# A change to a kernel

A Trainium2 kernel in Tile. Each change is traced through the code before it is run; then its result is given, and at the end why.

## The inputs

From the reference program:

~~~python
D_MODEL = 1024
BATCH = 1
SEQ = 1024
DEPTH = 1
N_META = 16
CHUNK = 128
META_PAD = CHUNK - N_META
RET_HEADS = 4
RET_DK = 128
RET_DV = 256
ATT_HEADS = 8
ATT_GROUPS = 2
ATT_HD = 128
WINDOW = 128
ROPE_THETA = 10000.0
EPS = 1e-6
NEG_INF = -1e30
RET_QK = RET_HEADS * RET_DK
RET_V = RET_HEADS * RET_DV
ATT_Q = ATT_HEADS * ATT_HD
ATT_KV = ATT_GROUPS * ATT_HD
IN_SPLIT = (RET_QK, RET_QK, RET_V, RET_V, ATT_Q, ATT_KV, ATT_KV, ATT_Q, D_MODEL, D_MODEL)
D_IN = 2 * RET_QK + 2 * RET_V + 2 * ATT_Q + 2 * ATT_KV + 2 * D_MODEL
kernel_name = "hybrid_retention_swa_encoder_block"
_drawn_inputs = setup_inputs
def setup_inputs(seed: int = 0) -> dict:
    key = jax.random.key(seed)
    ks = jax.random.split(key, 12)
    f32 = jnp.float32
    nrm = jax.random.normal
    base_decay = jnp.log(2.0 ** (5.0 + jnp.arange(RET_HEADS, dtype=f32)) - 1.0)
    return {
        "x": nrm(ks[0], (BATCH, SEQ, D_MODEL), f32),
        "meta_tokens": nrm(ks[1], (N_META, D_MODEL), f32),
        "pre_norm_w": 1.0 + 0.02 * nrm(ks[2], (DEPTH, D_MODEL), f32),
        "w_in": nrm(ks[3], (DEPTH, D_MODEL, D_IN), f32) * D_MODEL ** -0.5,
        "ret_decay_fwd": base_decay[None] + 0.1 * nrm(ks[4], (DEPTH, RET_HEADS), f32),
        "ret_decay_bwd": base_decay[None] + 0.1 * nrm(ks[5], (DEPTH, RET_HEADS), f32),
        "ret_norm_w": 1.0 + 0.02 * nrm(ks[6], (DEPTH, RET_V), f32),
        "w_ret_branch": nrm(ks[7], (DEPTH, RET_V, D_MODEL), f32) * RET_V ** -0.5,
        "attn_sink": 0.5 * nrm(ks[8], (DEPTH, ATT_HEADS), f32),
        "w_attn_branch": nrm(ks[9], (DEPTH, ATT_Q, D_MODEL), f32) * ATT_Q ** -0.5,
        "w_out": nrm(ks[10], (DEPTH, D_MODEL, D_MODEL), f32) * D_MODEL ** -0.5,
        "post_norm_w": 1.0 + 0.02 * nrm(ks[11], (DEPTH, D_MODEL), f32),
    }
def setup_inputs(seed=0):
    import zlib
    import numpy as np
    out = dict(_drawn_inputs(seed))
    spreads = {}
    factors = {}
    for name, (base, spread) in spreads.items():
        noise = np.random.default_rng([zlib.crc32(name.encode()), seed]).standard_normal(out[name].shape)
        drawn = base * np.exp(spread * noise) if base else spread * noise
        out[name] = __import__('jax').numpy.asarray(drawn.astype(out[name].dtype))
    for name, factor in factors.items():
        out[name] = (out[name] * factor).astype(out[name].dtype)
    return out
~~~

## The kernel

This version passes the check below. Parts that the changes do not touch are left out, as marked.

~~~python
from contextlib import ExitStack
import concourse.bass as bass
import concourse.tile as tile
from concourse import mybir
from concourse._compat import with_exitstack
F32 = mybir.dt.float32
R = mybir.dt.float32r
AF = mybir.ActivationFunctionType
ALU = mybir.AluOpType
D = 1024
SEQ = 1024
NM = 16
T = NM + SEQ
P = 128
KT = D // P
NB = SEQ // P
NH = 4
EPS = 1e-6
SCALE = 128 ** -0.5
PIECES = [(0, 272), (272, 528), (528, 784), (784, 1040)]
HALVES = [(16, 528), (528, 1040)]
MW = 416
LEFT = 48
FILL = (9, 9, 7, 7, 7, 7, 6, 6), (7,) * 8, (7, 6, 6, 6, 6, 6, 6, 5), (5, 5, 5, 5, 5, 5, 8)
PRE = {u: (2, 3) if u > 5 else (2,) for u in range(2, 14)}
U_QK, U_V, U_G = 0, 4, 8
U_AK, U_AV, U_AQ, U_AG = 12, 13, 14, 18
U_GR, U_GA = 22, 26
def cols(c):
    return (0, NM) if c == 0 else (NM + P * (c - 1), NM + P * c)
@with_exitstack
def block_kernel(ctx: ExitStack, tc: tile.TileContext, x0, xT, x, meta, w_in, w_rb, w_ab, w_out, post_w,
                 rope, tab, out):
    nc = tc.nc
    PSUM = bass.MemoryType.PSUM
    keep = ctx.enter_context(tc.tile_pool(name="keep", bufs=1))
    edge = ctx.enter_context(tc.tile_pool(name="edge", bufs=1, side="right"))
    w_stack = ExitStack()
    wp = w_stack.enter_context(tc.tile_pool(name="wp", bufs=1, side="right"))
    ps = ctx.enter_context(tc.tile_pool(name="ps", bufs=1, reuse_waits="tile", space=PSUM))
    dram = ctx.enter_context(tc.tile_pool(name="dram", bufs=1, space=bass.MemoryType.DRAM))
    banks = {"pj": 3, "p1": 2, "p2": 2, "p3": 1}
    def bank(tag, name):
        return ps.tile([P, 512], F32, tag=tag, bufs=banks[tag], name=name)
    pj, p1, p2, p3 = ((lambda name, tag=tag: bank(tag, name)) for tag in banks)
    oTr_d = dram.tile([KT, P, SEQ], F32, tag="oTr", name="oTr_d")
    oTa_d = dram.tile([KT, P, SEQ], F32, tag="oTa", name="oTa_d")
    rows_d = dram.tile([T], F32, tag="rows", name="rows_d")
    mx_d = dram.tile([KT, P, SEQ], F32, tag="mx", name="mx_d")
    tg_d = dram.tile([2 * KT, P, SEQ], F32, tag="tg", name="tg_d")
    e_d = {(u, p): dram.tile([P, 512], F32, tag=f"e{u}{p}", name=f"e{u}_{p}") for u in PRE for p in PRE[u]}
    xs_d = [dram.tile([4, P, 2, 512], F32, tag=f"xs{i}", name=f"xs{i}") for i in range(2)]
    pre_d = {n: [dram.tile([P, 4, 512], F32, tag=f"pre{n}{s}", name=f"pre{n}{s}") for s in range(2)]
             for n in ("T1", "T2", "T3", "T4")}
    latest = []
    def mm3(o, ah, al, bh, bl, first, last, free_group=False):
        kw = {"skip_group_check": True} if free_group else {}
        nc.tensor.matmul(o, ah, bh, start=first, stop=False, **kw)
        nc.tensor.matmul(o, al, bh, start=False, stop=False, **kw)
        latest[:] = [nc.tensor.matmul(o, ah, bl, start=False, stop=last, **kw).ins]
        return latest[0]
    def follow(*ins):
        st = ExitStack()
        for i in ins:
            st.enter_context(tc.issue_after(i))
        return st
    def pool_hi(o, i):
        return nc.gpsimd.tensor_scalar(o, i, 1.0, 1.0, op0=ALU.mult, op1=ALU.mult).ins
    def dve_lo(o, i, hi):
        return nc.vector.tensor_tensor(o, i, hi.bitcast(F32), ALU.subtract).ins
    vec = keep.tile([P, 2 * KT], F32, name="vec")
    nsink = edge.tile([P, 24], F32, name="nsink")[:, 0:4]
    dtab = keep.tile([P, 28], F32, name="dtab")
    rcol = keep.tile([P, 9], F32, name="rcol")
    rbc = keep.tile([P, T], F32, name="rbc")
    rnw = keep.tile([P, KT], F32, name="rnw")
    mhalf = keep.tile([P, 40], F32, name="mhalf")
    nc.vector.memset(mhalf, -0.5)
    def fetch_w(src, u):
        raw = [keep.tile([P, 4, 256], F32, tag="wr", bufs=2, name=f"wr{u}_{s}") for s in range(2)]
        for s, t in enumerate(raw):
            asked[:] = [nc.sync.dma_start(t, src[u, :, 4 * s:4 * s + 4, :]).ins]
        return raw
    asked = []
    def halves_w(u):
        hi, lo = [], []
        def split(t, act):
            h, l = (wp.tile([P, 4, 256], R, tag=f"w{x}", bufs=4, name=f"w{x}{u}_{len(hi)}") for x in "hl")
            if act:
                nc.scalar.copy(h, t)
            else:
                pool_hi(h, t)
            hi.append(h)
            lo.append(l)
            return dve_lo(l, t, h)
        return split, ((lambda k, a, b: hi[k // 4][:, k % 4, a:b]), (lambda k, a, b: lo[k // 4][:, k % 4, a:b]))
    def load_w(src, u, act=False):
        split, w = halves_w(u)
        for t in fetch_w(src, u):
            split(t, act)
        return w
    big = [keep.tile([P, KT, LEFT + T], R, name=f"big{s}") for s in range(2)]
    xh, xl = ([b[:, k, LEFT:LEFT + T] for k in range(KT)] for b in big)
    def proj(w, m0, a, b, name):
        wh, wl = w
        t = pj(name)
        for k in range(KT):
            mm3(t[:, 0:b - a], wh(k, m0, m0 + P), wl(k, m0, m0 + P), xh[k][:, a:b], xl[k][:, a:b],
                k == 0, k == KT - 1, True)
            if k < KT - 1:
                yield
        return t
    xm = wp.tile([P, KT, 32 + NM], R, name="xm")
    nc.vector.memset(xm.bitcast(F32), 0.0)
    def pack_meta():
        for i in range(2):
            for s in range(2):
                t = nc.vector.tensor_copy(xm[:, 4 * i:4 * i + 4, 32 * s:32 * s + NM],
                                          big[s][:, 4 * i:4 * i + 4, LEFT:LEFT + NM].bitcast(F32))
        return t.ins
# ... lines 121 to 137 left out
    ra = ra_stack.enter_context(tc.tile_pool(name="ra", bufs=1, reuse_waits="tile"))
    ident = ra.tile([P, P], F32, name="ident")
    cr = ra.tile([P, T], F32, name="cr")
    sr = ra.tile([P, T], F32, name="sr")
    def rope_late(t, a, b, o, nm):
        n = b - a
        m = ra.tile([P, 512], F32, tag="m", bufs=4, name=f"m_{nm}")
        nc.vector.tensor_tensor(m[:, 0:n], t[:, 0:n], sr[:, a:b], ALU.mult)
        nc.vector.tensor_tensor(o[:, 0:n], t[:, 0:n], cr[:, a:b], ALU.mult)
        for r in (0, 64):
            nc.gpsimd.dma_start(o[64 - r:128 - r, 0:n], m[r:r + 64, 0:n], accum_op=ALU.add)
    def rope_evac(t, a, b, o, nm):
        n = b - a
        m1, m2 = (ra.tile([P, 512], F32, tag="m", bufs=4, name=f"m{i}_{nm}") for i in (1, 2))
        nc.vector.tensor_tensor(m1[:, 0:n], t[:, 0:n], cr[:, a:b], ALU.mult)
        nc.vector.tensor_tensor(m2[64:128, 0:n], t[0:64, 0:n], sr[0:64, a:b], ALU.mult)
        rot = nc.vector.tensor_tensor(m2[0:64, 0:n], t[64:128, 0:n], sr[64:128, a:b], ALU.mult).ins
        nc.gpsimd.tensor_tensor(o[:, 0:n], m1[:, 0:n], m2[:, 0:n], ALU.add)
        return rot
    DT = ra.tile([P, NH, P], F32, name="DT")
    tabt = ra.tile([P, MW], F32, tag="tb", bufs=1, name="tabt")
    warm = ra.tile([P, 1], F32, name="warm")
    lg = ra.tile([P, 8], F32, name="lg")
    sumsq, ms, r2 = (ra.tile([P, 9], F32, name=n) for n in ("sumsq", "ms", "r2"))
    qd = ra.tile([P, 2 * NH, NB], F32, name="qd")
    kdr = ra.tile([P, 2 * NH, 9], F32, name="kdr")
    ra.tile([P, 56], F32, name="space_ra")
    nc.vector.memset(warm, 0.0)
    def exponentials(dect):
        v = nc.vector
        v.memset(ecst, 2.718281828459045)
        v.tensor_scalar(neg, dect, -1.0, None, op0=ALU.mult)
        v.tensor_scalar(lg, dect, 0.0, None, op0=ALU.min)
        return v.tensor_tensor(na, dect, neg, ALU.min).ins
    def decays():
        v = nc.vector
        v.tensor_scalar(e2, e, 2.0, None, op0=ALU.add)
        v.reciprocal(e2, e2)
        v.tensor_tensor(s_, e, e2, ALU.mult)
        v.tensor_tensor(ss, s_, s_, ALU.mult)
        return v.tensor_scalar(acc, ss, 1.0 / 17, None, op0=ALU.mult).ins
    def decay_series(js):
        for j in js:
            t = nc.vector.scalar_tensor_tensor(acc, acc, 1.0 / j, ss, op0=ALU.add, op1=ALU.mult)
        return t.ins
    def decay_exponents(idx):
        v = nc.vector
        v.scalar_tensor_tensor(acc, acc, 1.0, s_, op0=ALU.add, op1=ALU.mult)
        v.scalar_tensor_tensor(lg, acc, -2.0, lg, op0=ALU.mult, op1=ALU.add)
        v.tensor_tensor(ex[:, 0:16].rearrange("p (a b c) -> p a b c", a=2, b=2),
                        lg.rearrange("p (b c) -> p b c", b=2).unsqueeze(1).to_broadcast([P, 2, 2, 4]),
                        idx[:, 0:4].rearrange("p (a b) -> p a b", a=2).unsqueeze(3).to_broadcast([P, 2, 2, 4]), ALU.mult)
        v.tensor_scalar(ex[:, 16:20], lg[:, 0:4], idx[:, 4:5], None, op0=ALU.mult)
        return v.tensor_scalar(ex[:, 20:28], lg, float(P), None, op0=ALU.mult).ins
    def decay_columns():
        nc.gpsimd.tensor_tensor(dtab, ecst, ex, ALU.pow)
    def decay_table(hs):
        for h in hs:
            t = ra.tile([P, P], F32, tag="rw", bufs=3, name=f"dd{h}")
            nc.vector.tensor_scalar(t, tabt[:, 2 * P:3 * P], lg[:, 4 + h:5 + h], None, op0=ALU.mult)
            nc.vector.scalar_tensor_tensor(t, tabt[:, P:2 * P], lg[:, h:h + 1], t, op0=ALU.mult, op1=ALU.add)
            nc.scalar.activation(DT[:, h], t, AF.Exp)
    qk = {}
    def evac_qk0(*pieces):
        if 0 not in qk:
            qk[0] = [], ra.tile([P, 4, 272], F32, tag="kp", bufs=2, name="kr0")
        q, kt = qk[0]
        for i in pieces:
# ... lines 206 to 208 left out
            else:
                o = ra.tile([P, 512], F32, tag="q", bufs=6, name=f"qr0_{i}")
# ... lines 211 to 213 left out
    with tc.tile_pool(name="setup", bufs=1, reuse_waits="tile") as st:
        neg, na, e, e2, s_, ss, acc = (st.tile([P, 8], F32, name=n) for n in (
            "neg", "na", "e", "e2", "s_", "ss", "acc"))
        ecst, ex = (st.tile([P, 32], F32, name=n)[:, 0:28] for n in ("ecst", "ex"))
        head = st.tile([P, 40 + T], F32, name="head")
        dect, idx = head[:, 16:24], head[:, 24:29]
        xr = [head[:, 40:]] + [st.tile([P, T], F32, tag="xr", bufs=KT - 1, name=f"xr{k}") for k in range(1, KT)]
        wt = [], []
        raws = []
        for i in range(2):
            raws.append(keep.tile([P, 4, 256], F32, tag="wr", bufs=2, name=f"wr0_{i}"))
            for j, lst in enumerate(wt):
                lst.append(wp.tile([P, 4, 256], R, tag="wl" if j else "wh", bufs=4, name=f"w0_{i}_{j}"))
        wp.tile([P, 16], F32, name="space_w")
        def w0_part(k0, k1):
            v = tuple(t[k0 // 4][:, k0 % 4:k0 % 4 + k1 - k0] for t in (raws, wt[0], wt[1]))
            nc.sync.dma_start(v[0], w_in[U_QK, :, k0:k1, :])
            if k0 == 4:
                nc.scalar.copy(v[1], v[0])
            else:
                raised[k0] = pool_hi(v[1], v[0])
            return lambda: dve_lo(v[2], v[0], v[1])
        raised = {}
        nc.scalar.dma_start(head[:, 0:568], x0[:, 0:568])
# ... lines 238 to 250 left out
        nc.sync.dma_start(tabt[:, 0:3 * P], tab[:, MW:])
        w0 = tuple((lambda k, a, b, l=l: l[k // 4][:, k % 4, a:b]) for l in wt)
        idle = pj("idle")
        zeros = xm.rearrange("p k e -> p (k e)")
# ... lines 255 to 258 left out
        def qk0_mm(k):
            for m0, a, b, o in outs:
                mm3(o[:, 0:b - a], w0[0](k, m0, m0 + P), w0[1](k, m0, m0 + P), xh[k][:, a:b], xl[k][:, a:b],
                    k == 0, k == KT - 1)
        between = {1: lambda: third(), 2: decays, 3: lambda: fifth(), 4: lambda: decay_series((15, 13, 11, 9)),
                   5: lambda: decay_series((7, 5, 3)), 6: lambda: decay_exponents(idx)}
        done = None
        for k in range(KT):
# ... lines 267 to 296 left out
        for c in range(9):
            a, b = cols(c)
            t = st.tile([P, D if c < 7 else T], F32, tag="xn" if c < 7 else "xr", bufs=7 if c < 7 else KT - 1,
# ... lines 300 to 308 left out
        vmeta0 = ra.tile([P, 272], F32, tag="ak", bufs=2, name="vmeta0")[0:NM, 0:256]
        first = [projT(wv0, 0, "pv0_0", vmeta0), projT(wv0, 1, "pv0_1"), projT(wv0, 2, "pv0_2")]
    ra.tile([P, 32], F32, name="space_q")
# ... lines 312 to 325 left out
    def load_mask():
        mask.append(ra.tile([P, MW], F32, tag="tb", bufs=1, name="mask"))
        nc.sync.dma_start(mask[0], tab[:, 0:MW])
    def row_factors():
        nc.sync.dma_start(rows_d[0:NM].unsqueeze(1), rcol[0:NM, 0:1])
        nc.sync.dma_start(rows_d[NM:T].rearrange("(c p) -> p c", p=P), rcol[:, 1:9])
        nc.sync.dma_start(rbc, rows_d.partition_broadcast(P))
    def turn_factors(a, b):
        for t in (cr, sr):
            nc.vector.tensor_tensor(t[:, a:b], t[:, a:b], rbc[:, a:b], ALU.mult)
    def kd_(i, c, n):
        return kdr[0:n, i, c:c + 1]
    def qdf(h, c):
        return qd[:, h, c - 1:c]
    def qdb(h, c):
        return qd[:, NH + h, c - 1:c]
    def cdf(h):
        return dtab[:, 20 + h:21 + h]
    def cdb(h):
        return dtab[:, 24 + h:25 + h]
    va_stack = ExitStack()
    va = va_stack.enter_context(tc.tile_pool(name="va", bufs=1, reuse_waits="tile"))
    vah = va.tile([P, NB, 256], R, name="vah")
    vm = va.tile([P, 256], R, name="vm")
    vmt = va.tile([NM, 256], F32, name="vmt")
    r_stack = ExitStack()
    rp = r_stack.enter_context(tc.tile_pool(name="rp", bufs=1, reuse_waits="tile"))
    rp.tile([P, 48], F32, name="space_v")
    def space(name, n):
        if name not in spaces:
            spaces.append(name)
            rp.tile([P, n], F32, name=name)
    spaces = []
    def gen_qk(h):
        w = load_w(w_in, U_QK + h)
        q, kt = [], ra.tile([P, 4, 272], F32, tag="kp", bufs=2, name=f"kr{h}")
        qk[h] = (q, kt)
        for i, (a, b) in enumerate(PIECES):
            t = yield from proj(w, P, a, b, f"pk{h}_{i}")
            rope_late(t, a, b, kt[:, i], f"k{h}_{i}")
            yield
        for i, (a, b) in enumerate(HALVES):
            t = yield from proj(w, 0, a, b, f"pq{h}_{i}")
            o = ra.tile([P, 512], F32, tag="q", bufs=6, name=f"qr{h}_{i}")
# ... lines 370 to 373 left out
    def retention(h, fill, begin=lambda: None):
# ... lines 375 to 379 left out
        vmeta = rp.tile([NM, 256], F32, tag="vmeta", bufs=2, name=f"vmeta{h}")
# ... lines 381 to 383 left out
        def qs(ts, c):
            return ts[(c - 1) // 4][:, P * ((c - 1) % 4):P * ((c - 1) % 4) + P]
        def ksl(c):
            if c == 0:
                return kt[:, 0, 0:NM]
            i = (c - 1) // 2
            o = P * ((c - 1) % 2) + (NM if i == 0 else 0)
            return kt[:, i, o:o + P]
        def stage1(c):
            n = NM if c == 0 else P
            pv = first.pop(0) if first else projT(wv, c, f"pv{h}_{c}", vmeta)
            vh = rp.tile([P, 256], R, tag="vh", bufs=4, name=f"vh{h}_{c}")
            vl = rp.tile([P, 256], R, tag="vl", bufs=4, name=f"vl{h}_{c}")
# ... lines 397 to 404 left out
            for d in ("f", "b"):
# ... lines 406 to 410 left out
                a = rp.tile([P, P], R, tag="kh" + d, bufs=2, name=f"kh{d}{h}_{c}")
                b = rp.tile([P, P], R, tag="kl" + d, bufs=2, name=f"kl{d}{h}_{c}")
# ... lines 413 to 417 left out
            if c > 0:
                sd = rp.tile([P, P], F32, tag="sd", bufs=3, name=f"sd{h}_{c}")
                a = rp.tile([P, P], R, tag="sh", bufs=3, name=f"sh{h}_{c}")
                b = rp.tile([P, P], R, tag="sl", bufs=3, name=f"sl{h}_{c}")
# ... lines 422 to 426 left out
        def split_state(sr_, nm):
            space("space_S", 48)
            a = rp.tile([P, 256], R, tag="Sh", bufs=2, name=f"Sh{nm}")
            b = rp.tile([P, 256], R, tag="Sl", bufs=2, name=f"Sl{nm}")
            state["S"] = pool_hi(a, sr_)
            dve_lo(b, sr_, a)
            return a, b
        def stage2(c):
# ... lines 435 to 445 left out
            if "f" in kd:
                a, b = kd["f"]
                mm3(pk[:, 0:256], a[0:n], b[0:n], vh[0:n], vl[0:n], True, True)
                new = rp.tile([P, 256], F32, tag="S", bufs=2, name=f"Sf{h}_{c}")
# ... lines 450 to 462 left out
        kvb = [None] + [rp.tile([P, 256], F32, tag="kvb", bufs=NB - 1, name=f"kvb{h}_{c}") for c in range(1, NB)]
        op = [rp.tile([P, 256], F32, tag="op", bufs=NB, name=f"op{h}_{c}") for c in range(NB)]
        for i in range(2):
            qh.append(rp.tile([P, 512], R, tag="qh", bufs=2, name=f"qh{h}_{i}"))
            ql.append(rp.tile([P, 512], R, tag="ql", bufs=2, name=f"ql{h}_{i}"))
# ... lines 468 to 496 left out
        def finish(c):
# ... lines 498 to 501 left out
            if c % 2 == 0:
                ost[0] = rp.tile([P, 2, 256], F32, tag="ost", bufs=2, name=f"ost{h}_{c}")
# ... lines 504 to 510 left out
        for c in range(NB, 0, -1):
            o = op[c - 1]
            if c > 1:
                nxt = kvb[c - 1]
                if c < NB:
                    nxt = rp.tile([P, 256], F32, tag="S", bufs=2, name=f"Sb{h}_{c}")
# ... lines 517 to 524 left out
            bs = rp.tile([P, 6], F32, tag="bs", bufs=2, name=f"bs{h}_{c}")
            mv = rp.tile([P, 2], F32, tag="mv", bufs=2, name=f"mv{h}_{c}")
            rs = rp.tile([P, 1], F32, tag="rs", bufs=2, name=f"rs{h}_{c}")
            nc.vector.bn_stats(bs, o)
            nc.vector.bn_aggr(mv, bs)
            near = nc.vector.tensor_scalar(rs, mv[:, 1:2], EPS, None, op0=ALU.add).ins
            nc.gpsimd.tensor_tensor(rs, rs, mhalf[:, 0:1], ALU.pow)
            state["n", c] = lambda o=o, mv=mv, rs=rs: nc.vector.tensor_scalar(o, o, mv[:, 0:1], rs, op0=ALU.subtract,
                                                                              op1=ALU.mult)
            if c < NB:
                with tc.issue_after(near):
                    state["n", c + 1]()
            if c < 8:
# ... lines 538 to 545 left out
        state["n", 1]()
        pend.extend([lambda: finish(2), lambda: finish(1)])
    def filler(gens):
        def it():
            for g in gens:
                yield from g
        i = it()
        def fill(n=1):
            for _ in range(n):
                next(i, None)
        def drain():
            for _ in i:
                pass
        return fill, drain
    aq, aqs, wq = {}, {}, {}
    def split_q(hp, e_, i):
        o = aq[hp][e_, i].rearrange("p (t q) -> p t q", q=64)
        if (hp, i) not in aqs:
            aqs[hp, i] = [aw.tile([P, 1024], R, tag=f"aq{t}", bufs=2, name=f"aq{t}{hp}_{i}") for t in "hl"], set()
            if len(aqs) == 1:
                aw.tile([P, 48], F32, name="space_aq")
        h, l = (t.rearrange("p (t e q) -> p t e q", e=2, q=64)[:, :, e_] for t in aqs[hp, i][0])
        nc.scalar.copy(h, o)
        dve_lo(l, o, h)
        aqs[hp, i][1].add(e_)
    def fetch_aq(hp):
        raw = fetch_w(w_in, U_AQ + hp)
        split, wq[hp] = halves_w(U_AQ + hp)
        begun["q", hp] = lambda s: split(raw[s], True)
    def fetch_ak():
        raw = fetch_w(w_in, U_AK)
        split, w_ = halves_w(U_AK)
        wak.append(w_)
        begun["k", 1] = lambda s: split(raw[s], True)
    def half_w(which, i, s):
        begun[which, i](s)
    begun = {}
    def gen_aq(hp, i, es=(0, 1)):
        if not i:
            if hp not in wq:
                wq[hp] = load_w(w_in, U_AQ + hp)
            aq[hp] = {}
        a, b = HALVES[i]
        for e_ in es:
            t = yield from proj(wq[hp], P * e_, a, b, f"paq{hp}_{i}{e_}")
            o = ra.tile([P, 512], F32, tag="q", bufs=6, name=f"aq{hp}_{i}{e_}")
            rope_late(t, a, b, o, f"aq{hp}_{i}{e_}")
            aq[hp][e_, i] = o
            yield
# ... lines 595 to 597 left out
    def keys(g, i):
        if not i:
            kT[g] = [ra.tile([P, 4, 272], R, tag="kp", bufs=2, name=f"kT{s}{g}") for s in "hl"]
        kh, kl = kT[g]
        o = rotated_k.pop((g, i))
        s = NM if i == 0 else 0
        nc.scalar.copy(kh[:, i, 0:256], o[:, s:s + 256])
        dve_lo(kl[:, i, 0:256], o[:, s:s + 256], kh[:, i, 0:256])
        if i == 0:
            for j in range(4):
                nc.scalar.copy(kh[:, j, 256:272], o[:, 0:NM])
                dve_lo(kl[:, j, 256:272], o[:, 0:NM], kh[:, j, 256:272])
    def gen_ak(g, pieces_=range(4)):
        if not wak:
            wak.append(load_w(w_in, U_AK))
        for i in pieces_:
            a, b = PIECES[i]
            t = yield from proj(wak[0], P * g, a, b, f"pak{g}_{i}")
            o = rotated_k[g, i] = ra.tile([P, 272], F32, tag="ak", bufs=2, name=f"akr{g}_{i}")
            rope_late(t, a, b, o, f"ak{g}_{i}")
            if not g and i:
                keys(g, i - 1)
            yield
    def last_keys():
        keys(0, 3)
        return
        yield
    SUMS = ("T1", (0, 0), (0, 1), (0, 0)), ("T3", (0, 1), (1, 1), (0, 1)), ("T2", (1, 1), (1, 1), (0, 0)), (
        "T4", (1, 0), (1, 0), (1, 1))
    def sum_fetch(q):
        k, c = q // 2, slice(256 * (q % 2), 256 * (q % 2) + 256)
        for i in range(2):
            xsum[i] = t = ap.tile([P, 2, 256], F32, tag="xs", bufs=2, name=f"xs{i}{q}")
            nc.sync.dma_start(t, xT[4 * i + k, :, NM:T].rearrange("p (j t) -> p j t", j=2)[:, :, c])
    def sum_row(q, part):
        k, c = q // 2, slice(256 * (q % 2), 256 * (q % 2) + 256)
        if not part:
            for i, t in xsum.items():
                nc.scalar.activation(t, t, AF.Copy, scale=vec[:, 4 * i + k:4 * i + k + 1])
        x = {(i, j): t[:, j] for i, t in xsum.items() for j in range(2)}
        for _, o, a, b in SUMS[2 * part:2 * part + 2]:
            nc.vector.tensor_tensor(x[o], x[a], x[b], ALU.subtract)
        if part:
            for i, t in xsum.items():
                last["xs"] = nc.sync.dma_start(xs_d[i][k][:, :, c], t).ins
    xsum = {}
    def pre_load(k, src):
        w[k] = {}
        for i, j in ((0, 0), (0, 1), (1, 1), (1, 0)):
            w[k][i, j] = t = stage(f"w{i}{j}{k}", 1)
            src(t, 4 * i + k, j)
    def pre_split(k, i, behind):
        n, o, a, b = SUMS[i]
        x = w[k]
        with tc.issue_after(behind):
            nc.vector.tensor_tensor(x[o], x[a], x[b], ALU.subtract)
        h, l = (stage(f"w{n}{k}{e_}", s, R) for s, e_ in enumerate("hl"))
        nc.scalar.copy(h, x[o])
        nc.sync.dma_start(pre_d[n][0][:, k], h.bitcast(F32))
        dve_lo(l, x[o], h)
        nc.sync.dma_start(pre_d[n][1][:, k], l.bitcast(F32))
        if n == "T4":
            del w[k]
    w, near = {}, []
    gates = [U_G + u for u in range(4)] + [U_AG + u for u in range(4)] + [U_GR + u for u in range(8)]
    def pre_fetch(u):
        n = P * len(PRE[u])
        raw = [keep.tile([P, 4, 256], F32, tag="wr", bufs=2, name=f"we{u}_{j}") for j in range(len(PRE[u]))]
        for j, t in enumerate(reversed(raw)):
            nc.sync.dma_start(t[:, :, 0:n], w_in[gates[u], :, 4 - 4 * j:8 - 4 * j, 0:n])
        fetched_w[u] = raw
    def pre_sums(u, only=range(3)):
        raw, n = fetched_w[u], P * len(PRE[u])
        t = raw[-1]
        if n > P:
            v = t[:, :, P:n]
            for i in only:
                a, b, op = ((raw[0][:, :, P:n], v, ALU.add), (v, raw[0][:, :, 0:P], ALU.subtract),
                            (t[:, :, 0:P], v, ALU.subtract))[i]
                nc.vector.tensor_tensor(v, a, b, op)
    def pre_sum(u, i):
        pre_sums(u, (i,))
    def pre_parts(u):
        t, n = fetched_w.pop(u)[-1], P * len(PRE[u])
        h = wp.tile([P, 4, 256], R, tag="wh", bufs=4, name=f"weh{u}")[:, :, 0:n]
        l = wp.tile([P, 4, 256], R, tag="wl", bufs=4, name=f"wel{u}")[:, :, 0:n]
        nc.scalar.copy(h, t[:, :, 0:n])
        dve_lo(l, t[:, :, 0:n], h)
        parts[u] = h, l
    def gen_pre(u):
# ... lines 688 to 693 left out
        for p in PRE[u]:
# ... lines 695 to 701 left out
            o = ra.tile([P, 512], F32, tag="m", bufs=4, name=f"e{u}_{p}")
# ... lines 703 to 705 left out
    def hooked(gens, at):
        n = 0
        for g in gens:
            for _ in g:
                with follow(*marks("exp", "sum", "lo", "hi")):
                    for f, *a in at.get(n, ()):
                        f(*a)
                n += 1
                yield
    def pieces(gen, n):
        for _ in range(n):
            yield next(gen)
    def all_pre():
        for u in PRE:
            yield from gen_pre(u)
    pre, fetched_w, parts = all_pre(), {}, {}
    softmax, last = [], {}
    def marks(*names):
        return [last[m] for m in names if m in last]
# ... lines 725 to 729 left out
    def begin_head(h):
        works = ([gen_qk(h + 1), pieces(pre, (4, 4, 8)[h])] if h < 3 else
                 [gen_ak(0), pieces(pre, 8), last_keys(), gen_aq(0, 0)])
        fill, drain = filler(works)
        drains.append(drain)
        heads.append(retention(h, fill, (lambda: begin_head(h + 1)) if h < 3 else lambda: None))
        next(heads[h])
    with tc.issue_after(normed):
# ... lines 738 to 744 left out
    val = [ra.tile([P, 512], R, tag="q", bufs=6, name=f"val{b}") for b in range(NB // 2)]
    nc.vector.memset(vm.bitcast(F32), 0.0)
    def low_value(b):
        return val[b // 2][:, 256 * (b % 2):256 * (b % 2) + 256]
# ... lines 749 to 777 left out
    B = {n: [big[s][:, 4 * i:4 * i + 4, LEFT + half[j].start:LEFT + half[j].stop] for s in range(2)]
         for n, i, j in (("B11", 0, 0), ("T1", 0, 1), ("B21", 1, 0), ("B22", 1, 1))}
    PROD = {1: ("A11", "B11"), 2: ("A12", "B21"), 3: ("S4", "B22"), 4: ("A22", "T4"), 5: ("S1", "T1"),
# ... lines 781 to 783 left out
    def right(n, s, k):
        if n == "T4" and k == 3:
            return margins[s], lambda t: t.rearrange("p (a c) -> p a c", a=KT)
        return B[n][s][:, k], lambda t: t
    POST = {2: (0, 0), 7: (1, 1), 3: (0, 1), 4: (1, 0)}
    final = "o", 3, 4
    sub, mul, add = ALU.subtract, ALU.mult, ALU.add
    def stage(name, j=0, dt=F32):
        return (yp if j else lp).tile([P, 512], dt, tag=f"sg{int(j)}", bufs=8 if j else 7, name=name)
    def gtile(name):
        return gp.tile([P, 512], F32, tag="g", bufs=6, name=name)
    def split_b(n, k, src):
        (h, as_), (l, _) = (right(n, s, k) for s in range(2))
        nc.scalar.copy(h, as_(src))
        dve_lo(l, as_(src), h)
    class Phase:
        def __init__(self, nm, seq, load, post, fetch=None, apart=(), early=(), pre={}):
            self.nm, self.load, self.post, self.fetch, self.pre = nm, load, post, fetch, pre
            self.seq = [(u, p) for u, p in seq if p not in pre.get(u, ())]
            self.apart, self.early = apart, early
            self.raw, self.s, self.ops, self.u, self.e = {}, {}, {}, {}, {}
            self.cur = None
        def block(self, u, n):
            i, j = int(n[1]) - 1, int(n[2]) - 1
            if (u, j) not in self.raw:
                self.load(self.raw_tile(u, j), u, j)
            return self.raw[u, j][:, :, P * i:P * i + P]
        def raw_tile(self, u, j):
            t = (lp if u % 2 else keep).tile([P, 4, 256], F32, tag="wr", bufs=2, name=f"wr{self.nm}{u}_{j}")
            self.raw[u, j] = t
            return t
        def split(self, u, p, src):
            h, l = (lp.tile([P, 4, P], R, tag=t, bufs=LEAD, name=f"{t}{self.nm}{u}_{p}") for t in ("lh", "ll"))
            nc.scalar.copy(h, src)
            dve_lo(l, src, h)
            self.ops[u, p] = h, l
        def prepare(self, u, p):
# ... lines 821 to 835 left out
            elif p == 7:
                t = lp.tile([P, 4, P], F32, tag="st", bufs=3, name=f"st{self.nm}{u}S3")
                g(t, self.block(u, "A11"), self.block(u, "A21"), sub)
                self.split(u, 7, t)
            elif p == 5:
                t = self.s[u] = lp.tile([P, 4, P], F32, tag="st", bufs=3, name=f"st{self.nm}{u}S")
# ... lines 842 to 851 left out
            elif u in self.early:
                t = lp.tile([P, 4, P], F32, tag="st", bufs=3, name=f"st{self.nm}{u}S4")
# ... lines 854 to 892 left out
        def combine(self, u, p, st):
            def new(tag):
                return (lp if tag == "c1" else yp).tile([P, 512], F32, tag=tag, bufs=2, name=f"{tag}{self.nm}{u}")
            def copy(tag):
                st[tag] = new(tag)
                nc.scalar.copy(st[tag], st["X"][0])
            def plus(o, i, at):
                near[:] = [nc.vector.tensor_tensor(o, i, st[at][0], add).ins]
                return o
            def done(at):
                free.append(st[at][1])
# ... lines 904 to 933 left out
                self.post(u, 0, 1, plus(st["u2"], st["u2"], "V"))
                done("V")
            elif p == 3 and not early:
                self.post(u, 0, 1, plus(new("c5") if apart else st["u2"], st["u2"], "Y"))
                done("Y")
            elif p == 4 and apart:
                self.post(u, 1, 0, plus(st["u2"], st["u2"], "W"))
                done("W")
            elif p == 4:
                self.post(u, 1, 0, st["X"][0], new("c5"))
                done("X")
            if "u3" in st and "Y" in st and "c22" not in st:
                st["c22"] = plus(new("c5") if (self.nm, u) == final[:2] else st["u3"], st["u3"], "Y")
                self.post(u, 1, 1, st["c22"])
                if early or 3 in self.pre.get(u, ()) or (self.nm, u) == final[:2]:
                    done("Y")
    LEAD = 6
    ORDER = (1, 5, 6, 2, 7, 3, 4)
    def sequence(n, first=ORDER):
        if n % 2:
            l, o = sequence(n - 1, first), [(n - 1, p) for p in ORDER]
            return l[:14] + o[:5] + l[14:15] + o[5:] + l[15:]
        return [(u + e_, p) for u in range(0, n, 2) for p in (ORDER if u else first) for e_ in range(2)]
    def get_pre(n):
        for s in range(2):
            m = B[n][s].shape[1]
            nc.sync.dma_start(B[n][s].bitcast(F32), pre_d[n][s][:, 0:m])
            if m < 4:
                d, as_ = right(n, s, m)
                nc.sync.dma_start(d.bitcast(F32), as_(pre_d[n][s][:, m]))
    def get_sum(n):
        for k in range(4):
            t = stage(f"x{n}{k}", n in ("T2", "T3"))
            i, j = next(o for m, o, *_ in SUMS if m == n)
            nc.sync.dma_start(t, xs_d[i][k][:, j])
            split_b(n, k, t)
    def refill(nm, src):
        x = {}
        def load(i, j, ks=range(4)):
            def f():
                for k in ks:
                    x[i, j, k] = t = stage(f"{nm}{i}{j}{k}", j)
                    src(t, 4 * i + k, j)
            return f
        def minus(o, a, b):
            return lambda k: nc.vector.tensor_tensor(x[*o, k], x[*a, k], x[*b, k], sub)
        def split(n, i, j):
            return lambda k: split_b(n, k, x[i, j, k])
        def each(at, n, *fs):
            for k in range(4):
                at.setdefault(n + k if len(fs) > 1 else n + k // 2, []).extend([lambda f=f, k=k: f(k) for f in fs])
        def got(n):
            return lambda: get_pre(n)
        def step(at, n, f):
            for k, j in enumerate(n):
                at.setdefault(j, []).append(lambda k=k: f(k))
        if nm == "a":
            at = {-16: [load(0, 0)], -14: [load(1, 1)]}
            each(at, -13, split("B11", 0, 0))
            at.update({-11: [got("T1")], -10: [load(1, 0)], -9: [got("T2")], -5: [got("T3")], -1: [got("T4")]})
            each(at, -7, split("B21", 1, 0))
            each(at, -3, split("B22", 1, 1))
            return at
        at = {-17: [load(0, 0), load(0, 1)], -13: [load(1, 1)], -9: [load(1, 0, range(3))]}
        def sooner(k):
            with tc.issue_after(near[0]):
                minus((0, 1), (0, 1), (0, 0))(k)
        step(at, (-15, -14, -13, -12), sooner)
        step(at, (-13, -12, -11, -10), split("B11", 0, 0))
        step(at, (-11, -10, -9, -8), split("T1", 0, 1))
        step(at, (-9, -8, -7, -6), minus((0, 1), (1, 1), (0, 1)))
        step(at, (-7, -6, -5, -4), split("T2", 0, 1))
        step(at, (-5, -4, -3, -2), minus((0, 0), (0, 1), (0, 0)))
        step(at, (-3, -2, -1, 3), split("B21", 1, 0))
        step(at, (-1, 0, 1, 3), minus((0, 1), (1, 0), (0, 1)))
        at[0].append(load(1, 0, (3,)))
        step(at, (0, 1, 2, 4), split("T3", 0, 0))
        step(at, (4, 5, 6, 7), split("B22", 1, 1))
        step(at, (7, 8, 9, 10), split("T4", 0, 1))
        return at
    def run(phases):
        jobs = [(ph, u, p) for ph, _ in phases for u, p in ph.seq]
        hooks, i = {}, 0
        for ph, src in phases:
            i += len(ph.seq)
            if src:
                for j, f in refill(ph.nm, src).items():
                    hooks.setdefault(i + j, []).extend(f)
        for u in (0, 1):
            hooks.setdefault(len(jobs) - len(ph_o.seq) - 11 + u, []).insert(0, lambda u=u: ph_o.block(u, "A11"))
        for k in range(4):
            hooks[12 * k + 16] = [lambda k=k: pre_load(k, act_src(w_out))]
            for i in range(4):
                hooks[12 * k + 20 + 2 * i] = [lambda k=k, i=i: pre_split(k, i, near[0])]
        n = 0
        for i, (ph, u, p) in enumerate(jobs):
            while n < min(i + LEAD, len(jobs)):
                q, u_, p_ = jobs[n]
                q.prepare(u_, p_)
                n += 1
            yield
            ph.product(u, p)
            for f in hooks.get(i, ()):
                f()
    def w_loader(src, u0=None):
        def load(t, u, j):
            nc.sync.dma_start(t, src[u0[u] if u0 else u, :, 4 * j:4 * j + 4, :])
        return load
    def act_src(d):
        def src(o, k, j):
            nc.sync.dma_start(o, d[k, :, 512 * j:512 * j + 512])
        return src
    late, fetched = [], {}
    def z_fetch(u, i, j):
        if u < 8:
            d = (oTr_d if u < 4 else oTa_d)[2 * (u % 4) + i, :, 512 * j:512 * j + 512]
            v = gtile(f"v{u}{i}{j}")
            nc.sync.dma_start(v, d)
            fetched[u, i, j] = v, d
    def z_post(u, i, j, o, to=None):
        s = slice(512 * j, 512 * j + 512)
        to = o if to is None else to
        nc.vector.tensor_tensor(to, o, rbc[:, half[j]], mul)
        while late:
            late.pop()()
        if u >= 8:
            nc.scalar.activation(to, to, AF.Tanh, scale=0.5)
            nc.sync.dma_start(tg_d[2 * (u - 8) + i, :, s], to)
            return
        if u in (0, 1):
            z_fetch(u, i, j)
        v, d = fetched.pop((u, i, j))
        nc.scalar.activation(to, to, AF.Silu)
        def gated():
            nc.vector.tensor_tensor(to, to, v, mul)
            nc.sync.dma_start(d, to)
        late.append(gated)
    def kept(br, u, j):
        return br and j and u > 1
    def y_fetch(br):
        def fetch(u, i, j):
            s = slice(512 * j, 512 * j + 512)
            g = gtile(f"tg{br}_{u}{i}{j}")
            nc.sync.dma_start(g, tg_d[KT * br + 2 * u + i, :, s])
            m = None
            if kept(br, u, j):
                m = gtile(f"mr{u}{i}{j}")
                nc.sync.dma_start(m, mx_d[2 * u + i, :, s])
            fetched[br, u, i, j] = g, m
        return fetch
    def y_post(br):
        def post(u, i, j, o, to=None):
            s = slice(512 * j, 512 * j + 512)
            to = o if to is None else to
            g, m = fetched.pop((br, u, i, j))
            nc.vector.scalar_tensor_tensor(to, g, 1.0, o, op0=ALU.add, op1=ALU.mult)
            d = mx_d[2 * u + i, :, s]
            if m is not None:
                for b in range(2):
                    if (b, 1) not in ph_o.raw:
                        ph_o.raw_tile(b, 1)
                    v = slice(256 * b, 256 * b + 256)
                    nc.vector.tensor_tensor(ph_o.raw[b, 1][:, 2 * (u - 2) + i, :], to[:, v], m[:, v], ALU.add)
            elif br:
                nc.gpsimd.dma_start(d, to, accum_op=ALU.add)
            else:
                nc.sync.dma_start(d, to)
        return post
    pw = rbc[:, 0:D]
    rows, xres = {}, {}
    def o_head():
        nc.sync.dma_start(pw, post_w.partition_broadcast(P))
        nc.vector.tensor_scalar(pw, pw, 0.5, None, op0=mul)
    def o_load(t, u, j):
        nc.sync.dma_start(t, mx_d[4 * j:4 * j + 4, :, 256 * (u ^ 2):256 * (u ^ 2) + 256].rearrange("k p t -> p k t"))
    def o_post(u, i, j, o, to=None):
        if not rows:
            o_head()
        r = 2 * (u ^ 2) + i
        s = slice(512 * j, 512 * j + 512)
        if r not in rows:
            rows[r] = (gp.tile([P, 3], F32, tag="ms2", bufs=4, name=f"ms2_{r}"), [], [])
            if u == 3:
                xres[i] = (lp if i else keep).tile([P, 4, 256], F32, tag="wr", bufs=2, name=f"xres{i}")
# ... lines 1118 to 1129 left out
    def square(r, m2, c, o):
        m1 = rows[r][2]
        jk = gtile(f"jk{r}_{c}")
        nc.scalar.activation(jk[:, 0:o.shape[1]], o, AF.Square, accum_out=m2[:, c:c + 1])
        if not m1:
            m1.append(gp.tile([P, 1], F32, tag="ms1", bufs=4, name=f"ms1_{r}"))
            nc.vector.tensor_scalar(m1[0], m2[:, c:c + 1], 0.25 / D, EPS, op0=ALU.mult, op1=ALU.add)
        else:
            nc.vector.scalar_tensor_tensor(m1[0], m2[:, c:c + 1], 0.25 / D, m1[0], op0=ALU.mult, op1=ALU.add)
    def o_out(r):
        m2, parts, (m1,) = rows[r]
        nc.gpsimd.tensor_tensor(m1, m1, mhalf[:, 0:1], ALU.pow)
        for s, to, o in parts:
            if r in (2, 3):
                nc.vector.scalar_tensor_tensor(to, to, m1, o[:, s], op0=ALU.mult, op1=ALU.add)
                nc.sync.dma_start(out[P * r:P * r + P, s], to)
                continue
            nc.vector.scalar_tensor_tensor(to, o, m1, pw[:, s], op0=ALU.mult, op1=ALU.mult)
            nc.gpsimd.dma_start(out[P * r:P * r + P, s], to, accum_op=ALU.add)
    def o_tail(o, a):
        m2, parts, _ = rows[3]
        s = slice(a, a + 256)
        square(3, m2, 2 * (a // 256), o[:, s])
        scaled = nc.vector.tensor_tensor(o[:, s], o[:, s], pw[:, s], mul).ins
        if a:
            with tc.issue_after(scaled):
                for c, t, _ in parts:
                    nc.vector.tensor_tensor(t, t, pw[:, c], mul)
            parts.append((slice(0, 512), o, xres[1]))
            o_out(3)
# ... lines 1160 to 1163 left out
    steps = run([(Phase("z", sequence(16, (1, 3, 2, 5, 6, 7, 4)), w_loader(w_in, gates), z_post, z_fetch,
                        early=(0, 1), pre=PRE),
                  act_src(oTr_d)),
                 (Phase("r", sequence(4), w_loader(w_rb), y_post(0), y_fetch(0)), act_src(oTa_d)),
                 (Phase("a", sequence(4), w_loader(w_ab), y_post(1), y_fetch(1)), act_src(w_out)),
                 (ph_o, None)])
    a_stack = ExitStack()
    aw = w_stack.enter_context(tc.tile_pool(name="aw", bufs=1, reuse_waits="tile", side="right"))
    ap = a_stack.enter_context(tc.tile_pool(name="ap", bufs=1, reuse_waits="tile"))
    ap.tile([P, 48], F32, name="space_p")
    pm = [ap.tile([P, 256], R, name=f"pm{i}") for i in range(2)]
    for t in pm:
        nc.vector.memset(t.bitcast(F32), 0.0)
    late_mask = aw.tile([P, 320], F32, name="late_mask")[:, 0:272]
    nc.vector.memset(late_mask, 0.0)
    nc.vector.tensor_copy(late_mask[:, 192:256], mask[0][:, 272:336])
    weights = [ap.tile([P, 2, 401], F32, name=f"p{i}") for i in range(2)]
# ... lines 1181 to 1183 left out
    def attention():
        oa = [None]
        raw = [aw.tile([P, 337], F32, tag=f"raw{x_}", bufs=1, name=f"raw{x_}") for x_ in range(2)]
        st1, st2 = {}, {}
        def window(n, x_):
            if n == 0:
                return 0, 272, (late_mask if x_ else mask[0][:, 144:416]), [(0, 0), (1, 128)], 256
            start = 272 * ((n - 1) // 2) + 128 * ((n - 1) % 2) + 64 * x_
            wid = (208 if x_ else 272) if n == 7 else 336
            own, moff = (128, 256) if n % 2 else (144, 128)
            blocks = [(n - 1, -64 * x_), (n, own - 64 * x_), (n + 1, 272 - 64 * x_)]
            return start, wid, mask[0][:, 0:wid], blocks[:2 if n == 7 else 3], moff - 64 * x_
        def stage1(hp, n):
# ... lines 1197 to 1199 left out
            nm_ = ap.tile([P, 2], F32, tag="nm", bufs=3, name=f"nm{hp}_{n}")
            den = ap.tile([P, 2], F32, tag="den", bufs=3, name=f"den{hp}_{n}")
# ... lines 1202 to 1206 left out
            for x_ in range(2):
# ... lines 1208 to 1211 left out
                if n == 0 and hp:
                    raw[x_] = aw.tile([P, 337], F32, tag=f"raw{x_}", bufs=1, name=f"raw{hp}_{x_}")
# ... lines 1214 to 1225 left out
            both = ap.tile([P, 2, 2, NM], F32, tag="pm2", bufs=2, name=f"pm2_{hp}_{n}")
            ends = hp == 3 and n > 5
            for x_, (wid, w0, _, _) in enumerate(sides):
                v = pp[:, x_, w0:w0 + wid]
                if ends:
                    softmax.append(nc.scalar.activation(v, v, AF.Copy, scale=den[:, x_:x_ + 1]).ins)
                else:
                    nc.gpsimd.tensor_scalar(v, v, den[:, x_:x_ + 1], 1.0, op0=ALU.mult, op1=ALU.mult)
            for x_, (_, w0, _, moff) in enumerate(sides):
                w_ = pp[:, x_, w0 + moff:w0 + moff + NM].unsqueeze(1).to_broadcast([P, 2, NM])
                if ends:
                    softmax.append(nc.scalar.copy(both[:, x_], w_).ins)
                else:
                    pool_hi(both[:, x_], w_)
            pt = [lambda o, x_=x_, w0=w0: pp[:, x_, w0 + o:w0 + o + P] for x_, (_, w0, _, _) in enumerate(sides)]
            st1[hp, n] = (pt, [b for _, _, b, _ in sides], both.rearrange("p a b c -> p (a b c)"))
        def stage2(hp, n):
# ... lines 1243 to 1253 left out
            ah = ap.tile([P, 512], R, tag="pah", bufs=2, name=f"pah{hp}_{n}")
            al = ap.tile([P, 512], R, tag="pal", bufs=2, name=f"pal{hp}_{n}")
# ... lines 1256 to 1263 left out
            if len(blocks) > 2:
                bh_ = ap.tile([P, 256], R, tag="pbh", bufs=2, name=f"pbh{hp}_{n}")
                bl_ = ap.tile([P, 256], R, tag="pbl", bufs=2, name=f"pbl{hp}_{n}")
# ... lines 1267 to 1274 left out
        def stage3(hp, n):
            g = hp // 2
            bl, m = st2.pop((hp, n))
            po = p3(f"po{hp}_{n}")
            for j, (b, h_, l_) in enumerate(bl):
                mm3(po[:, 0:256], *(t[:, P * g:P * g + P] for t in (vah[:, b], low_value(b))), h_, l_, j == 0, False)
            latest[:] = [nc.tensor.matmul(po[:, 0:256], vm[:, P * g:P * g + P], m, start=False,
                                          stop=True).ins]
            if n % 2 == 0:
                oa[0] = ap.tile([P, 2, 256], F32, tag="oa", bufs=2, name=f"oa{hp}_{n}")
# ... lines 1285 to 1297 left out
        with follow(*latest):
            stage1(0, 0)
        for k, (hp, n) in enumerate(chunks):
            ends = k >= len(chunks) - 2
            if not k:
# ... lines 1303 to 1329 left out
    BEGUN = {0: [(fetch_aq, 1)], 9: [(half_w, 'q', 1, 0)], 10: [(sum_fetch, 0)], 12: [(half_w, 'q', 1, 1)],
# ... lines 1331 to 1351 left out
    def x_to_out(r):
        with tc.issue_after(last["xs"]):
            nc.sync.dma_start(out[P * r:P * r + 2 * P], x[P * r:P * r + 2 * P])
# ... lines 1355 to 1358 left out
    lp = ctx.enter_context(tc.tile_pool(name="lp", bufs=1, reuse_waits="tile", side="right"))
# ... lines 1360 to 1373 left out
    yp, gp, yt = (ctx.enter_context(tc.tile_pool(name=n, bufs=1, reuse_waits="tile")) for n in ("yp", "gp", "yt"))
    for n in ("T2", "T3", "T4"):
        B[n] = [yt.tile([P, 3 if n == "T4" else 4, 512], R, name=f"{n}{s}")[:, :, :] for s in range(2)]
# ... lines 1377 to 1399 left out
def arrange(inputs):
# ... lines 1401 to 1403 left out
    def units(w, order):
        n = w.shape[1]
        w = w.reshape(KT, P, n // P, P)[:, :, order]
        return con(w.reshape(KT, P, n // 256, 256).transpose(2, 1, 0, 3))
# ... lines 1408 to 1415 left out
    small = [i["pre_norm_w"][0].reshape(KT, P).T, i["ret_norm_w"][0].reshape(KT, P).T, np.tile(dec, (P, 1)), idx,
             np.repeat(i["attn_sink"][0].reshape(4, 2).T, P // 2, 0), np.zeros((P, 7), np.float32)]
    nat = list(range(8))
    return {
# ... lines 1420 to 1425 left out
        "w_ab": units(i["w_attn_branch"][0], nat),
        "w_out": con(i["w_out"][0].reshape(KT, P, D)),
        "post_w": con(i["post_norm_w"][0]),
        "rope": rope,
        "tab": tab,
    }
_OUT = ((SEQ, D), "float32")
def kernel(**inputs):
# ... lines 1434 to 1438 left out
    for name, a in arrange(inputs).items():
        arrays[f"in_{name}_dram"] = a
        args.append(nc.dram_tensor(f"in_{name}_dram", a.shape, mybir.dt.from_np(a.dtype), kind="ExternalInput").ap())
    args.append(nc.dram_tensor("out_0_dram", _OUT[0], mybir.dt.from_np(np.dtype(_OUT[1])), kind="ExternalOutput").ap())
# ... lines 1443 to 1447 left out
~~~

## The check

Each version is built for the chip and then run in the instruction-level simulator with its race detector on. The run must end, and the outputs must be finite and agree with the reference within bounds. A version can fail by a data race, a semaphore race, a deadlock, NaN or inf, wrong values, a read of memory that it has not written, or a refusal by the build. The simulator fills memory that was never written with NaN and refuses most reads of bytes that still belong to an earlier tile. Tile gives a tile its slot at its first write; tiles of one tag take their slots in the order in which the code first writes them, while other ready work may be reordered; a deadlock over slots is found when the kernel is built. The race detector takes semaphore waits and drains, with what follows from them, as order. Queue order serves between TensorE's matmuls and transposes, except in the row-tile case below; on another engine it does not order a compute instruction's write after an earlier compute instruction's read, whatever the distance. It also counts as data races, when nothing orders them, two engines on one PSUM bank and 32-partition quadrant, reads included; two matmuls from different row tiles of one tiling mode into one bank and quadrant; and two Pool instructions in which different Q7 cores both read or both write the same 16 partitions, the cores being counted from each operand's start partition. A wait on an engine's compute instruction covers its earlier compute instructions. Most reads of SBUF or PSUM bytes last written under another tensor's name are refused, padding included.

## Change 1, to the kernel above

~~~diff
--- before.py
+++ after.py
@@ -1021,10 +1021,10 @@
                     hooks.setdefault(i + j, []).extend(f)
         for u in (0, 1):
             hooks.setdefault(len(jobs) - len(ph_o.seq) - 11 + u, []).insert(0, lambda u=u: ph_o.block(u, "A11"))
-        for k in range(4):
-            hooks[12 * k + 16] = [lambda k=k: pre_load(k, act_src(w_out))]
+        for k, at in enumerate((16, 26, 46, 58)):
+            hooks[at] = [lambda k=k: pre_load(k, act_src(w_out))]
             for i in range(4):
-                hooks[12 * k + 20 + 2 * i] = [lambda k=k, i=i: pre_split(k, i, near[0])]
+                hooks[at + 4 + 2 * i] = [lambda k=k, i=i: pre_split(k, i, near[0])]
         n = 0
         for i, (ph, u, p) in enumerate(jobs):
             while n < min(i + LEAD, len(jobs)):
~~~

### Trace

1. The diff has one hunk, in `run`.
   - The loop `for k in range(4)` with starts 12k+16 becomes `enumerate((16, 26, 46, 58))`.
   - `hooks[at]` takes `pre_load(k, ...)`, and `hooks[at + 4 + 2 * i]` takes `pre_split(k, i, near[0])` for i = 0..3.
   - Touched indirectly: tags `sg0` (7 slots, pool `lp`) and `sg1` (8 slots, pool `yp`), and the DRAM tiles `pre_d["T1".."T4"]`. No shape, PSUM bank or engine changes.

2. Keys before the change, by hand.
   - k=0: load 16, splits 20, 22, 24, 26.
   - k=1: load 28, splits 32 to 38.
   - k=2: load 40, splits 44 to 50.
   - k=3: load 52, splits 56 to 62.
   - All 20 keys are distinct.

3. Keys after the change.
   - k=0: load 16, splits 20, 22, 24, 26.
   - k=1: load 26, splits 30, 32, 34, 36.
   - k=2: load 46, splits 50, 52, 54, 56.
   - k=3: load 58, splits 62, 64, 66, 68.
   - Key 26 appears twice. Do both entries survive? The line is a plain assignment, `hooks[at] = [lambda k=k: pre_load(k, act_src(w_out))]`, with no `setdefault` and no `extend`. At k=0, i=3 the key 26 holds `pre_split(0, 3, ...)`. At k=1 the same key is replaced by a list holding only `pre_load(1, ...)`. The split is dropped, and 19 hooks remain.

4. Do the assignments also erase refill hooks set earlier?
   - The z phase has 16·7 = 112 products. `PRE` removes one each for u = 2..5 (4) and two each for u = 6..13 (16), so 92 jobs remain.
   - Its refill begins at key -17, that is 92 - 17 = 75. The new largest key is 68.
   - The `ph_o.block` keys lie at len(jobs) - 28 - 11 and the next, which is 137 and 138 with 92 + 28 + 28 + 28 = 176 jobs, given an o sequence of 28. Nothing else is overwritten.

5. What does the lost call do? `SUMS[3]` is `("T4", (1, 0), (1, 0), (1, 1))`. So `pre_split(0, 3, ...)` would form T4 for k=0 and issue `nc.sync.dma_start(pre_d[n][0][:, k], h.bitcast(F32))` and the same for `pre_d[n][1][:, k]` with n="T4", k=0. It would also run `del w[k]`. The printed lines hold no other writer of `pre_d["T4"][s][:, 0]`; `get_pre` only reads it. The calls for k = 1, 2, 3 fill columns 1, 2 and 3 alone.

6. Does the surviving `w[0]` entry raise an error or stall? It is only a dictionary entry. The tile `w[0][1, 0]` is loaded by DMA and never read. Its release depends on its accessors, here the load alone, so its `sg1` slot frees after that load. Per k there are now 4 loads and 4 low parts, 7 uses for k=0. The next loads at 26 take later slots in the same write order, each earlier user being complete without waiting on a later one. No slot cycle follows from these lines.

7. Do the other moved calls still have their inputs? `pre_load(1)` at 26 precedes splits 30 to 36; 46 precedes 50 to 56; 58 precedes 62 to 68. Within one k the order T1, T3, T2, T4 is unchanged. `near[0]` is used first at job 20, as before. The last write to `pre_d` comes at job 68, well before the first read.

8. Who reads the missing column? `refill("a", ...)` has `-9: [got("T2")], -5: [got("T3")], -1: [got("T4")]`. The a phase ends at index 92 + 28 + 28 = 148, so `get_pre("T4")` runs at hook 147. There `m = B[n][s].shape[1]`, and `B["T4"]` is built with `3 if n == "T4" else 4`, so m = 3. The line `nc.sync.dma_start(B[n][s].bitcast(F32), pre_d[n][s][:, 0:m])` reads columns 0, 1 and 2 for both s. Column 0 was never written: P × 512 floats in each of two DRAM tiles.

9. Could the read be harmless? `PROD` has `4: ("A22", "T4")` and `right(n, s, k)` returns `B[n][s][:, k]` for k=0, so the final phase would use this column. The tag `preT4{s}` belongs to each tile alone, so no other tensor fills it with finite data. The bytes hold the simulator's NaN fill.

10. Weighing: the overwritten key is fixed in Python while the program is traced, so the missing write is certain on every schedule. No earlier race, slot cycle or operand refusal follows from the printed lines. The first event is the DMA in `get_pre("T4")` reading DRAM that no instruction wrote. If that DMA were allowed to copy the bytes, NaN would then reach product 4 of the output phase. The forecast is a failure by an unwritten read, with NaN as the alternative form of the same fault.

Verdict before the run: it reads memory that it has not written, or goes out of bounds (chance of passing: 2 in 100).

### Result

The version produced NaN or inf.

~~~text
NonfiniteError: preT40_102 has 65536 nan elements, 33.33333333333333%
~~~

## Trying a fix

Steps 3, 5 and 8 hold. The message's `preT40` is tag `preT4` with s=0; `_102` is likely a suffix. Its 65536 NaN elements are 128 × 512, one of the three columns `get_pre("T4")` reads, hence 33.33%: column 0, whose write was lost at key 26.

~~~diff
--- before.py
+++ after.py
@@ -1023,7 +1023,7 @@
             hooks.setdefault(len(jobs) - len(ph_o.seq) - 11 + u, []).insert(0, lambda u=u: ph_o.block(u, "A11"))
         for k, at in enumerate((16, 26, 46, 58)):
-            hooks[at] = [lambda k=k: pre_load(k, act_src(w_out))]
+            hooks.setdefault(at, []).append(lambda k=k: pre_load(k, act_src(w_out)))
             for i in range(4):
-                hooks[at + 4 + 2 * i] = [lambda k=k, i=i: pre_split(k, i, near[0])]
+                hooks.setdefault(at + 4 + 2 * i, []).append(lambda k=k, i=i: pre_split(k, i, near[0]))
         n = 0
         for i, (ph, u, p) in enumerate(jobs):
~~~

All 20 calls now survive at the chosen starts. At key 26 `pre_split(0, 3, near[0])` runs before `pre_load(1, ...)`, so column 0 of T4 is written and `w[0]` is removed. The order of first writes in `sg0` and `sg1` equals that of the passing kernel, and no tile size changes. The remaining risk is a slot wait between the four loads at 26 and the last T4 split, but that split needs nothing later, so a cycle is unlikely. Chance of passing: 93 in 100.

The patched version passed the check.

The run confirms that keeping both calls at key 26 restores the finite result; the patched version was not run on a chip. The patch cures the fault and keeps all four starts, with no added order. By the printed keys, only the append for `pre_load` meets an existing list. The one for `pre_split` always finds its key free, so it is a safeguard, and neither changed line was tested alone.

## Why change 1 failed

The deciding rule comes from the code: `hooks[at] = [...]` holds one list per key, and a second assignment replaces the first. Before the change each k had its own five keys, with the last split at 12k + 26 and the next load at 12k + 28, so no key repeated.

A chip (not run) would be harmed: no instruction writes the column there either, so product 4 of the output phase would use leftover DRAM bytes.

The trace in hindsight. The cause and the tile were right; the way it surfaces was ranked wrongly. Step 3 decided it, and steps 5 and 8 carried it to the read.

Step 10's "a failure by an unwritten read, with NaN as the alternative form" is false in its ranking: the result is NaN elements. Step 9's statement that the bytes hold the NaN fill is borne out.

Recounted and right: 19 surviving hooks, 92 z jobs, refill from key 75, `get_pre("T4")` at 147. Step 4's "given an o sequence of 28" rests on left-out lines, but that length cancels: 148 - 11 = 137. Step 9 leans on `product`, whose body is left out, for the use of the column.

To carry over. When a change respaces entries that are stored by plain assignment under computed keys, list every key and look for a repeat, since a repeat silently drops the earlier work. Then follow the dropped call to the tile it alone writes.
